# A change to a kernel

A Trainium2 kernel in raw Bass. Each change is traced through the code before it is run; then its result is given, and at the end why.

## The inputs

From the reference program:

~~~python
D_MODEL = 1024
BATCH = 1
SEQ = 256
DEPTH = 2
CHUNK = 64
N_MIXERS = 2
LRU_WIDTH = D_MODEL
LRU_BLOCKS = 8
LRU_BLOCK = LRU_WIDTH // LRU_BLOCKS
CONV_WIDTH = 4
LRU_C = 8.0
FOX_HEADS = 16
FOX_HEAD_DIM = D_MODEL // FOX_HEADS
Q_BLOCK = 2 * CHUNK
D_FF = 7 * D_MODEL // 2
N_EXPERTS = 8
TOP_K = 2
RMS_EPS = 1e-6
N_LRU = (DEPTH + 1) // 2
N_FOX = DEPTH // 2
N_DENSE = (DEPTH + 1) // 2
N_MOE = DEPTH // 2
kernel_name = "hybrid_rglru_fox_moe_trunk"
_drawn_inputs = setup_inputs
def setup_inputs(seed: int = 0) -> dict:
    key = jax.random.key(seed)
    ks = jax.random.split(key, 24)
    f32 = jnp.float32
    nrm = lambda k, shape, s: jax.random.normal(k, shape, f32) * s
    D = D_MODEL
    u = jax.random.uniform(ks[8], (N_LRU, LRU_WIDTH), f32, minval=0.9, maxval=0.999)
    a0 = u ** (1.0 / LRU_C)
    log_lambda = jnp.log(a0) - jnp.log1p(-a0)
    return {
        "x": nrm(ks[0], (BATCH, SEQ, D), 1.0),
        "norm_mix": 1.0 + nrm(ks[1], (DEPTH, D), 0.01),
        "norm_ffn": 1.0 + nrm(ks[2], (DEPTH, D), 0.01),
        "lru_w_in": nrm(ks[3], (N_LRU, D, 2 * LRU_WIDTH), D ** -0.5),
        "lru_conv_w": nrm(ks[4], (N_LRU, CONV_WIDTH, LRU_WIDTH), CONV_WIDTH ** -0.5),
        "lru_conv_b": nrm(ks[5], (N_LRU, LRU_WIDTH), 0.01),
        "lru_w_a": nrm(ks[6], (N_LRU, LRU_BLOCKS, LRU_BLOCK, LRU_BLOCK), LRU_BLOCK ** -0.5),
        "lru_b_a": nrm(ks[7], (N_LRU, LRU_WIDTH), 0.01),
        "lru_w_x": nrm(ks[9], (N_LRU, LRU_BLOCKS, LRU_BLOCK, LRU_BLOCK), LRU_BLOCK ** -0.5),
        "lru_b_x": nrm(ks[10], (N_LRU, LRU_WIDTH), 0.01),
        "lru_log_lambda": log_lambda,
        "lru_w_out": nrm(ks[11], (N_LRU, LRU_WIDTH, D), LRU_WIDTH ** -0.5),
        "fox_w_in": nrm(ks[12], (N_FOX, D, 4 * D + FOX_HEADS), D ** -0.5),
        "fox_b_f": jax.random.uniform(ks[13], (N_FOX, FOX_HEADS), f32, minval=1.0, maxval=6.0),
        "fox_q_gain": 1.0 + nrm(ks[14], (N_FOX, FOX_HEAD_DIM), 0.01),
        "fox_k_gain": 1.0 + nrm(ks[15], (N_FOX, FOX_HEAD_DIM), 0.01),
        "fox_w_out": nrm(ks[16], (N_FOX, D, D), D ** -0.5),
        "ffn_w_gate": nrm(ks[17], (N_DENSE, D, D_FF), D ** -0.5),
        "ffn_w_up": nrm(ks[18], (N_DENSE, D, D_FF), D ** -0.5),
        "ffn_w_down": nrm(ks[19], (N_DENSE, D_FF, D), D_FF ** -0.5),
        "moe_router": nrm(ks[20], (N_MOE, D, N_EXPERTS), D ** -0.5),
        "moe_w_gate": nrm(ks[21], (N_MOE, N_EXPERTS, D, D_FF), D ** -0.5),
        "moe_w_up": nrm(ks[22], (N_MOE, N_EXPERTS, D, D_FF), D ** -0.5),
        "moe_w_down": nrm(ks[23], (N_MOE, N_EXPERTS, D_FF, D), D_FF ** -0.5),
    }
def setup_inputs(seed=0):
    import zlib
    import numpy as np
    out = dict(_drawn_inputs(seed))
    spreads = {}
    factors = {'lru_b_a': 8.0, 'lru_b_x': 4.031, 'fox_q_gain': 4.012, 'fox_k_gain': 4.042}
    for name, (base, spread) in spreads.items():
        noise = np.random.default_rng([zlib.crc32(name.encode()), seed]).standard_normal(out[name].shape)
        drawn = base * np.exp(spread * noise) if base else spread * noise
        out[name] = __import__('jax').numpy.asarray(drawn.astype(out[name].dtype))
    for name, factor in factors.items():
        out[name] = (out[name] * factor).astype(out[name].dtype)
    return out
~~~

## The kernel

This version passes the check below. Parts that the changes do not touch are left out, as marked.

~~~python
from contextlib import ExitStack
import concourse.bass as bass
from concourse import mybir
P = 128
D = 1024
KT = D // P
T = 256
TT = T // P
F = 3584
CW = 512
UK = 4
FC = F // CW
H = 16
HD = D // H
E = 8
# ... lines 16 to 20 left out
HR = 3
RR = 7
FFN_UNITS = FC * 6
N_IN = 8
N_FFN = N_IN + 4
N_FOX = N_FFN + FFN_UNITS
N_FOXOUT = N_FOX + 16
N_MOE = N_FOXOUT + 4
EARLY = (N_MOE + FFN_UNITS - RR - 2, N_MOE + FFN_UNITS - RR - 1)
assert FFN_UNITS % HR == 0 and FFN_UNITS % RR == 0
# ... lines 31 to 38 left out
def down(c):
    return base(c + 1) + 4 if c < FC - 1 else FFN_UNITS - 2
PAIRS = 4
PAIR_W = [2 * CW, 2 * CW, 2 * CW, CW]
PAIR_U = [w // CW * 2 for w in PAIR_W]
def group_table(jobs):
    units, place = [], {}
    def stage(kind, p, steps):
# ... lines 47 to 49 left out
        for n in steps:
            for job in reversed(range(jobs)):
                place[kind, job, p, n] = len(units)
                units.append((job, "GUD".index(kind), row + n * tiles, col, width))
    for p in range(PAIRS):
        steps = range(PAIR_U[p])
        stage("G", p, steps)
        if p and jobs == 2:
            stage("D", p - 1, range(0, 2))
        stage("U", p, steps)
        if p:
            stage("D", p - 1, range(2 if jobs == 2 else 0, PAIR_U[p - 1]))
    stage("D", PAIRS - 1, range(PAIR_U[PAIRS - 1]))
    assert len(units) == jobs * FFN_UNITS == len(place)
    return units, place
# ... lines 65 to 76 stand in the diff
        return at(n, per, self.i)
    def twice(self, n):
        return at(n, 2, self.i)
    def unit(self, kind, job, p, n):
        return self.place[kind, job, p, n % PAIR_U[p]]
    def landed(self, pos):
        return at(16 * (pos // RR + 1), 16 * 2 * FFN_UNITS // RR, self.i)
FIRST_H = Group("H", N_MOE, 0)
SECOND_H = Group("H", N_MOE + FFN_UNITS, 1)
PAIRS_M = N_MOE + 2 * FFN_UNITS
LOOPS, LOOPS_MAX = 2, 7
NC = 4 + 2 * (LOOPS_MAX + 1)
def early_at(m, group):
    return EARLY.index(m) if group in (None, FIRST_H) and m in EARLY else None
def raw_place(m, group):
    first = group in (None, FIRST_H)
    if first and m < EARLY[0]:
        return m, m - RR
    return m - len(EARLY), m - RR - (len(EARLY) if first and m <= EARLY[-1] + RR else 0)
def hybrid_trunk(nc, x, norm_mix, norm_ffn, lru_w_in, lru_conv_w, lru_conv_b, lru_w_a, lru_b_a, lru_w_x, lru_b_x,
                 lru_log_lambda, lru_w_out, fox_w_in, fox_b_f, fox_q_gain, fox_k_gain, fox_w_out, ffn_w_gate,
                 ffn_w_up, ffn_w_down, moe_router, moe_w_gate, moe_w_up, moe_w_down, out):
    with ExitStack() as ctx:
        def sem(name):
            return ctx.enter_context(nc.semaphore(name))
        def sb(name, shape, dt=F32, where=None):
            return (where or ctx).enter_context(nc.sbuf_tensor(name, shape, dt))
        ps = ctx.enter_context(nc.psum_tensor("ps", [P, 8, CW], F32))
        raw = sb("raw", [P, RR, UK * CW])
        whi = sb("whi", [P, HR, UK * CW], F32R)
        wlo = sb("wlo", [P, HR, UK * CW], F32R)
        X = sb("X", [P, TT, D])
        with ExitStack() as r3:
            rows3 = sb("rows3", [P, 3 * D], where=r3)
        with ExitStack() as l3:
# ... lines 112 to 124 left out
        head_row = sb("head_row", [P, H], F32R)
# ... lines 126 to 133 left out
        mhalf = sb("mhalf", [P, H])
        PAR_CONVW, PAR_CONVB, PAR_BA, PAR_BX, PAR_LAM, PAR_MIX, PAR_FFN = 0, 32, 40, 48, 56, 64, 80
        GAIN = [PAR_MIX, PAR_FFN, PAR_MIX + KT, PAR_FFN + KT]
        wf = sb("wf", [P, KT, H])
        wf2 = sb("wf2", [P, KT, 2 * H], F32R)
        bf = sb("bf", [P, H])
        qkg = sb("qkg", [P, 2])
        fx = sb("fx", [P, 8, TT, H])
        nF = sb("nF", [P, TT, H])
# ... lines 143 to 154 left out
        with ExitStack() as a1:
# ... lines 156 to 163 left out
        with ExitStack() as a2:
# ... lines 165 to 167 left out
        with ExitStack() as a3:
# ... lines 169 to 174 left out
            with ExitStack() as k3:
                kT_hi = sb("kT_hi", [P, KT, T], F32R, where=k3)
                kT_lo = sb("kT_lo", [P, KT, T], F32R, where=k3)
            with ExitStack() as g3:
# ... lines 179 to 181 left out
        with ExitStack() as a4:
            with ExitStack() as h4:
                hn = sb("hn", [P, TT, D], where=h4)
            with ExitStack() as t4:
# ... lines 186 to 190 left out
            with ExitStack() as g4:
                gb = sb("gb", [P, D], where=g4)
            gt = sb("gt", [P, 2 * CW], where=a4)
            with ExitStack() as l4:
                gl = sb("gl", [P, 2 * CW], where=l4)
            gl_r = sb("gl_r", [P, 2 * CW], F32R, where=a4)
            S = sb("S", [P, TT, 2 * P], F32R, where=a4)
            ST = sb("ST", [P, 2, T], F32R, where=a4)
            tk = sb("tk", [P, 12, TT, E], where=a4)
            tv = sb("tv", [P, 8, TT], where=a4)
            with ExitStack() as e4:
                early_b = sb("early_b", [P, UK * CW], where=e4)
            aTl = sb("aTl", [P, 2, 2 * UK, P], F32R, where=a4)
# ... lines 204 to 209 stand in the diff
            cols = sb("cols", [P, 2 * TT, 2], where=a4)
            weight = sb("weight", [P, 2], where=a4)
        probs = [rows3[:, i * 12 * P:(i + 1) * 12 * P].rearrange("p (a k) -> p a k", k=P) for i in range(2)]
        qf = xpad[:, :, 0:T]
        early = [rows3[:, 0:UK * CW], early_b[:]]
        hTf_hi, hTf_lo = (h[:].rearrange("p k t -> p (k t)") for h in (hT_hi, hT_lo))
        xg_hi, xg_lo = (h[:, 0:D].rearrange("p (k s) -> p k s", s=P) for h in (hTf_hi, hTf_lo))
# ... lines 217 to 221 left out
        T_BANK = {"H": (2, 2), "HL": (0, 4)}
        landed = [sem(f"landed{i}") for i in range(RR)]
        hi_done = sem("hi_done")
        lo_done = sem("lo_done")
        used = sem("used")
        x_in, par_in, wax_in, small_in, gb_in = (sem(s) for s in ("x_in", "par_in", "wax_in", "small_in", "gb_in"))
        consts, pow_done, gx_done = sem("consts"), sem("pow_done"), sem("gx_done")
        par_T, xn_T, gate_r, gate_i, f_mm, f_cum, f_T, qk_T, scored, probs_T, pv_done, o_T, routed, slotted = (
            sem(s) for s in ("par_T", "xn_T", "gate_r", "gate_i", "f_mm", "f_cum", "f_T", "qk_T", "scored",
                             "probs_T", "pv_done", "o_T", "routed", "slotted"))
        sumsq, h_hi, lam_exp, small_hi, xp_in, gelu, sig_r, sig_i, a_exp, th_done, mult_done, z_hi = (
            sem(s) for s in ("sumsq", "h_hi", "lam_exp", "small_hi", "xp_in", "gelu", "sig_r", "sig_i", "a_exp",
                             "th_done", "mult_done", "z_hi"))
        f_silu, f_ahi, squared, f_exp, fT_hi_done, qk_hi, v_hi, g_sig, exped, pT_hi_done, o_hi, w_exp, hn_hi_done = (
            sem(s) for s in ("f_silu", "f_ahi", "squared", "f_exp", "fT_hi_done", "qk_hi", "v_hi", "g_sig",
                             "exped", "pT_hi_done", "o_hi", "w_exp", "hn_hi_done"))
        chain, par_done, ms_done, xn_done, h_lo, conv_done, lam_neg, lam_done, small_lo, m2_done, z_done, z_lo = (
            sem(s) for s in ("chain", "par_done", "ms_done", "xn_done", "h_lo", "conv_done", "lam_neg", "lam_done",
                             "small_lo", "m2_done", "z_done", "z_lo"))
        x_done, f_act, f_alo, f_neg, f_log, f_negF, fT_lo_done, ssq_done, qn_done, qk_lo, v_lo, nmax = (
            sem(s) for s in ("x_done", "f_act", "f_alo", "f_neg", "f_log", "f_negF", "fT_lo_done", "ssq_done",
                             "qn_done", "qk_lo", "v_lo", "nmax"))
        pT_lo_done, o_done, o_lo, hn_done, hn_lo_done, picked, w_diff, blocks, zeros, edges, qkg_done, const_r = (
            sem(s) for s in ("pT_lo_done", "o_done", "o_lo", "hn_done", "hn_lo_done", "picked", "w_diff", "blocks",
                             "zeros", "edges", "qkg_done", "const_r"))
        m_T, m_TS, m_gat = (sem(s) for s in ("m_T", "m_TS", "m_gat"))
        m_scat = [sem(f"m_scat{j}") for j in range(2)]
        m_yhi, m_silu, m_thi, m_ST, m_xh = (sem(s) for s in ("m_yhi", "m_silu", "m_thi", "m_ST", "m_xh"))
        m_ylo, m_acc, m_act, m_tlo, m_S, m_xl, m_col, m_fin = (
            sem(s) for s in ("m_ylo", "m_acc", "m_act", "m_tlo", "m_S", "m_xl", "m_col", "m_fin"))
        l_gcopy, l_gsum, l_silu, l_ucopy, l_usum, l_act, l_T, l_thi, l_tlo = (
            sem(s) for s in ("l_gcopy", "l_gsum", "l_silu", "l_ucopy", "l_usum", "l_act", "l_T", "l_thi", "l_tlo"))
        out_done, sumsq_v, par_in2 = sem("out_done"), sem("sumsq_v"), sem("par_in2")
        early_in = [sem(f"early_in{i}") for i in range(len(EARLY))]
        def unit_of(w, rows, col):
# ... lines 257 to 282 left out
        par_loads = [(par_rows[r0:r0 + n, :], src) for r0, n, src in (
# ... lines 284 to 288 left out
        def _(sp):
            for t in range(TT):
                sp.dma_start(X[:, t], x[0, t * P:(t + 1) * P, :]).then_inc(x_in, 16)
            for load in par_loads[4:]:
                sp.dma_start(*load).then_inc(par_in2, 16)
            for n, (w, rows, col) in enumerate(front_units()):
                if n >= RR:
                    sp.wait_ge(lo_done, n - RR + 1)
                sp.dma_start(raw[:, n % RR].rearrange("p (k n) -> p k n", k=UK), unit_of(w, rows, col)
                             ).then_inc(landed[n % RR], 16)
                if n == 4:
                    sp.dma_start(wax[:, 0], lru_w_a[0].rearrange("h i j -> i h j")).then_inc(wax_in, 16)
                    sp.dma_start(wax[:, 1], lru_w_x[0].rearrange("h i j -> i h j")).then_inc(wax_in, 16)
            def expert_load(group, i, experts):
                job, matrix, row, col, width = group.table[i]
                tiles = UK * CW // width
                src = expert_w[matrix][bass.ds(experts[job], 1), row * P:(row + tiles) * P, col:col + width].rearrange(
                    "o (k p) n -> p (o k) n", p=P)
                m = group.m0 + i
                n = early_at(m, group)
                if n is not None:
# ... lines 310 to 316 stand in the diff
                expert_load(FIRST_H, i, (0,))
            sp.wait_ge(probs_T, 12)
            expert_load(FIRST_H, EARLY[0] - N_MOE, (0,))
            for i in (5, 6):
                expert_load(FIRST_H, i, (0,))
            sp.wait_ge(o_T, 4)
            expert_load(FIRST_H, EARLY[1] - N_MOE, (0,))
            for i in range(7, FFN_UNITS):
                if N_MOE + i not in EARLY:
                    expert_load(FIRST_H, i, (0,))
            def expert_at(col):
                return sp.value_load(ids[0:1, col], min_val=0, max_val=E - 1)
            sp.wait_ge(blocks, 1)
            second = expert_at(slice(2, 3))
            for i in range(FFN_UNITS):
                expert_load(SECOND_H, i, (second,))
            loops = sp.value_load(nblk_i[0:1, 0:1], min_val=LOOPS, max_val=LOOPS_MAX)
            with sp.Fori(0, loops) as n:
                group = Group("HL", PAIRS_M, 2, n)
                experts = tuple(expert_at(bass.ds(n * 2 + 4 + job, 1)) for job in range(2))
                for i in range(2 * FFN_UNITS):
                    expert_load(group, i, experts)
            experts = tuple(expert_at(bass.ds(loops * 2 + 4 + job, 1)) for job in range(2))
            for i in range(2 * FFN_UNITS):
                expert_load(Group("HL", PAIRS_M, 2, loops), i, experts)
            for n in range(4):
                j, t = n // 2, n % 2
                sp.wait_ge(m_fin, j + 1)
                sp.dma_start(out[0, t * P:(t + 1) * P, j * CW:(j + 1) * CW], X[:, t, j * CW:(j + 1) * CW]
                             ).then_inc(out_done, 16)
            sp.wait_ge(out_done, 64)
        @block.gpsimd
        def _(pool):
# ... lines 350 to 369 left out
            pool.dma_start(wf[:], fox_w_in[0][:, 4 * D:4 * D + H].rearrange("(k p) h -> p k h", p=P)
# ... lines 371 to 395 left out
            pool.memset(weight[:], 0.0).then_inc(zeros, 1)
            rms_pow(3)
        @block.scalar
        def _(act):
            nxt = [0]
            def hi_to(n, group=None):
                first = 0 if group is None else group.m0
# ... lines 403 to 408 stand in the diff
                        act.wait_ge(early_in[n_early], 16)
                    else:
                        pos = raw_place(m, group)[0]
# ... lines 412 to 419 stand in the diff
                    act.wait_ge(sumsq, r)
                nc.scalar.activation(junk[:], X[:, 0, :], ACT.Square, accum_out=ss[:, 2 * r:2 * r + 1]
                                     ).then_inc(sumsq, 1)
            def stream_squares(r, half):
                for t in range(TT):
                    act.wait_ge(x_done, 2 * r - 1 + half)
                    act.wait_ge(sumsq, 4 * r - 6 + 2 * half + t)
                    nc.scalar.activation(junk[:, 0:CW], X[:, t, half * CW:(half + 1) * CW], ACT.Square,
                                         accum_out=ssh[:, r % 2, half, t:t + 1]).then_inc(sumsq, 1)
            def transposed_hi(r):
                for k in range(KT):
                    act.wait_ge(xn_T, 4 * r + k // 2 + 1)
                    nc.scalar.activation(hT_hi[:, k], ps[:, k // 2, (k % 2) * T:(k % 2 + 1) * T], ACT.Copy,
# ... lines 433 to 443 left out
            for ch in range(2):
                hi_to(2 * ch + 3)
                act.wait_ge(used, 2 * ch + 2)
                for i in range(2):
                    bank = 4 + 2 * ch + i
                    nc.scalar.activation(xpad[:, 4 * ch + 2 * i:4 * ch + 2 * i + 2, CONV - 1:],
                                         ps[:, bank].rearrange("p (c t) -> p c t", t=T), ACT.Copy).then_inc(xp_in, 1)
            for ch in range(2):
                hi_to(6 + ch)
                for ready, done, dst, par0, bank0 in ((gate_r, sig_r, rg, PAR_BA, 4), (gate_i, sig_i, gi, PAR_BX, 6)):
                    for i in range(4):
                        c = 4 * ch + i
                        act.wait_ge(ready, 2 * (c // 2) + 2)
                        nc.scalar.activation(dst[:, c], ps[:, bank0 + i // 2, (i % 2) * T:(i % 2 + 1) * T],
                                             ACT.Sigmoid, bias=par[:, par0 + c:par0 + c + 1]).then_inc(done, 1)
# ... lines 459 to 468 left out
            for ch in range(2):
                act.wait_ge(used, 2 * ch + 6)
# ... lines 471 to 473 left out
            for g in range(2):
                act.wait_ge(z_done, g + 1)
                nc.scalar.activation(hT_hi[:, 4 * g:4 * g + 4], yb[:, 4 * g:4 * g + 4], ACT.Copy).then_inc(z_hi, 1)
# ... lines 477 to 480 left out
            nc.scalar.activation(wf2[:, :, 0:H], wf[:], ACT.Copy).then_inc(small_hi, 1)
            nc.scalar.activation(rw2[:, :, 0:E], rw[:], ACT.Copy).then_inc(small_hi, 1)
# ... lines 483 to 486 left out
            for c in range(FC):
                hi_to(N_FFN + base(c) + 3)
                act.wait_ge(used, N_FFN + base(c) + 2)
# ... lines 490 to 495 left out
                nc.scalar.activation(fT_hi[:, c % 2], sil[:], ACT.Copy).then_inc(f_ahi, 1)
# ... lines 497 to 500 left out
            for cc in range(5):
# ... lines 502 to 504 left out
                act.wait_ge(used, m + 1)
# ... lines 506 to 512 left out
                else:
                    for t in range(TT):
                        nc.scalar.activation(V_hi[:, t, 0:CW], ps[:, bank + t], ACT.Copy,
# ... lines 516 to 519 left out
                if cc == 4:
                    act.wait_ge(f_T, 1)
                    nc.scalar.activation(nFT[0:H, :], ps[0:H, 4, 0:T], ACT.Copy).then_inc(fT_hi_done, 1)
                if 1 <= cc <= 4:
# ... lines 524 to 526 left out
                    nc.scalar.activation(dst.rearrange("p c t -> p (c t)"),
                                         ps[:, 2 * q:2 * q + 2].rearrange("p b n -> p (b n)"), ACT.Copy,
# ... lines 529 to 540 left out
            def probs_hi(*rounds):
                for r in rounds:
# ... lines 543 to 545 left out
                    nc.scalar.activation(pT_hi[:, r % 2].rearrange("p a k -> p (a k)"),
                                         ps[:, 3 * (r // 3 % 2) + r % 3], ACT.Copy).then_inc(pT_hi_done, 1)
            def late_values_hi():
                act.wait_ge(used, N_FOX + 14)
                for t in range(TT):
                    nc.scalar.activation(V_hi[:, t, CW:D], ps[:, 6 + t], ACT.Copy, scale=rstd[:, 4 + t:5 + t]
                                         ).then_inc(v_hi, 1)
            def gate_sigmoid(half):
                act.wait_ge(used, N_FOX + 12 + 4 * half)
# ... lines 555 to 557 left out
            def outputs_T_hi(*rounds):
                for r in rounds:
                    act.wait_ge(o_T, r + 1)
                    nc.scalar.activation(qT_hi[:, 2 * r:2 * r + 2].rearrange("p k t -> p (k t)"), ps[:, O_BANKS[r]],
                                         ACT.Copy).then_inc(o_hi, 1)
# ... lines 563 to 592 left out
            for t in range(TT):
                act.wait_ge(hn_done, t + 1)
                nc.scalar.activation(hn_hi[:, t], hn[:, t], ACT.Copy).then_inc(hn_hi_done, 1)
# ... lines 596 to 601 left out
            def gathered_hi(group):
                act.wait_ge(m_gat, group.nth(1, 2))
                if group.jobs == 1:
                    nc.scalar.activation(xg_hi[:].rearrange("p k s -> p (k s)"), both(4), ACT.Copy).then_inc(m_xh, 1)
                else:
                    nc.scalar.activation(xg_hi[:], pair_view()[:, :, 0:P], ACT.Copy)
                    nc.scalar.activation(xl[:, :, 0:HD], pair_view()[:, :, P:P + HD], ACT.Copy).then_inc(m_xh, 1)
            def gathered_lo(group):
                act.wait_ge(m_gat, group.nth(2, 2))
                if group.jobs == 1:
                    nc.scalar.activation(xg_lo[:].rearrange("p k s -> p (k s)"), both(6), ACT.Copy).then_inc(m_xl, 1)
                else:
                    nc.scalar.activation(xg_lo[:], pair_view()[:, :, 0:P], ACT.Copy)
                    nc.scalar.activation(xl[:, :, HD:P], pair_view()[:, :, P:P + HD], ACT.Copy).then_inc(m_xl, 1)
            def y_to_hi(job, done, weighed):
                act.wait_ge(used, done)
                act.wait_ge(m_ST, weighed)
                nc.scalar.activation(y_hi[job], both(2 * job), ACT.Copy, scale=weight[:, job:job + 1]
                                     ).then_inc(m_yhi, 1)
            def silu(group, p):
                act.wait_ge(used, group.units(group.unit("G", 0, p, -1) + 1))
                nc.scalar.activation(gt[:, 0:PAIR_W[p]], both(4, PAIR_W[p]), ACT.Silu).then_inc(m_silu, 1)
# ... lines 624 to 629 stand in the diff
                act.wait_ge(used, group.units(group.unit(kind, 1, p, -1) + 1))
                nc.scalar.activation(gl_lo[:, 0:PAIR_W[p]],
                                     ps[HD:P, 6:8].rearrange("p b n -> p (b n)")[:, 0:PAIR_W[p]], ACT.Copy
                                     ).then_inc(l_gcopy if kind == "G" else l_ucopy, 1)
            def light_silu(group, p):
                act.wait_ge(l_gsum, group.light(p + 1, PAIRS))
                nc.scalar.activation(gl[0:HD, 0:PAIR_W[p]],
                                     ps[0:HD, 6:8].rearrange("p b n -> p (b n)")[:, 0:PAIR_W[p]], ACT.Silu
                                     ).then_inc(l_silu, 1)
            def light_T_hi(group, p):
                n = PAIR_W[p] // P
                act.wait_ge(l_T, group.light(p + 1, PAIRS))
                nc.scalar.activation(aTl[:, p % 2, 0:n, 0:HD],
                                     both(6 if p else 2).rearrange("p (a s) -> p a s", s=P)[:, 0:n, 0:HD], ACT.Copy
                                     ).then_inc(l_thi, 1)
            def selection_T(group):
                act.wait_ge(m_TS, group.nth(1))
                if group.jobs == 2:
                    act.wait_ge(m_scat[1], group.nth(0))
                else:
                    act.wait_ge(zeros, 3)
                nc.scalar.activation(ST[:, 0:group.jobs].rearrange("p j t -> p (j t)"), ps[:, 0, 0:group.jobs * T],
                                     ACT.Copy)
                nc.scalar.activation(weight[:, 0:group.jobs], ps[:, 1, 0:3 * group.jobs:3], ACT.Copy
                                     ).then_inc(m_ST, 1)
            def gathered(group, following):
                gathered_hi(following)
                hi_to(group.jobs * FFN_UNITS - 1, group)
                nxt[0] = 0
# ... lines 659 to 661 left out
            def single(group, following, converted):
                nxt[0] = converted
                hi_to(2, group)
                if group is SECOND_H:
                    y_to_hi(0, group.units(0), group.nth(0))
                for p in range(PAIRS):
# ... lines 668 to 676 left out
            def pair(group, following):
                unit = group.unit
                nxt[0] = 2
                y_to_hi(1, group.units(-1), group.nth(0))
                hi_to(3, group)
                y_to_hi(0, group.units(0), group.nth(0))
                for p in range(PAIRS):
# ... lines 684 to 709 left out
                if following is None:
                    hi_to(2 * FFN_UNITS - 1, group)
                else:
                    gathered(group, following)
            gathered_hi(FIRST_H)
            gathered_lo(FIRST_H)
            single(FIRST_H, SECOND_H, HR)
            single(SECOND_H, Group("HL", PAIRS_M, 2), 2)
            act.wait_ge(blocks, 1)
            loops = act.value_load(nblk_i[0:1, 0:1], min_val=LOOPS, max_val=LOOPS_MAX)
            with act.Fori(0, loops) as n:
                pair(Group("HL", PAIRS_M, 2, n), Group("HL", PAIRS_M + 2 * FFN_UNITS, 3, n))
            last = Group("HL", PAIRS_M, 2, loops)
            pair(last, None)
            y_to_hi(1, last.units(2 * FFN_UNITS - 1), last.nth(1))
            y_to_hi(0, last.units(2 * FFN_UNITS), last.nth(1))
        @block.tensor
        def _(pe):
            mm = nc.tensor.matmul
            def tokens_unit(m, b, src, k0, tiles, dst, first, last, steps=range(UK)):
                pe.wait_ge(lo_done, at(m + 1, FFN_UNITS, b))
                for k in steps:
                    for t in range(tiles):
                        hi, lo = src(k0 + k, t)
                        mm(dst(t), hi, whi[:, m % HR, k * CW:(k + 1) * CW], start=first and k == 0, stop=False)
                        mm(dst(t), hi, wlo[:, m % HR, k * CW:(k + 1) * CW], start=False, stop=False)
                        ins = mm(dst(t), lo, whi[:, m % HR, k * CW:(k + 1) * CW], start=False, stop=last and k == UK - 1)
                    if k == UK - 1:
                        ins.then_inc(used, 1)
            def weights_unit(m, bank, half):
                pe.wait_ge(lo_done, m + 1)
                for c in range(4):
                    dst = ps[:, bank + c // 2, (c % 2) * T:(c % 2 + 1) * T]
                    for k in range(UK):
                        kk = half * UK + k
                        wh, wl = (w[:, m % HR, k * CW + c * P:k * CW + (c + 1) * P] for w in (whi, wlo))
                        mm(dst, wh, hT_hi[:, kk], start=half == 0 and k == 0 and c % 2 == 0, stop=False,
                           skip_group_check=True)
                        mm(dst, wh, hT_lo[:, kk], start=False, stop=False, skip_group_check=True)
                        ins = mm(dst, wl, hT_hi[:, kk], start=False, stop=half == 1 and k == UK - 1,
                                 skip_group_check=True)
                ins.then_inc(used, 1)
            def transposes(src, done, banks=(0, 1, 2, 3), k0=0):
                for n, bank in enumerate(banks):
                    for k in range(2):
                        for t in range(TT):
                            ins = nc.tensor.transpose(ps[:, bank, k * T + t * P:k * T + (t + 1) * P],
                                                      src(t, k0 + 2 * n + k), ident[:])
                    ins.then_inc(done, 1)
# ... lines 759 to 772 left out
            def lru_gates(ch):
                for g, (bank0, done, read) in enumerate(((4, gate_r, sig_r), (6, gate_i, sig_i))):
                    for i in range(4):
# ... lines 776 to 780 left out
                        mm(ps[:, bank0 + i // 2, (i % 2) * T:(i % 2 + 1) * T], wax[:, g, c], xc[:, c],
                           start=i % 2 == 0, stop=True, skip_group_check=True).then_inc(done, 1)
# ... lines 783 to 823 left out
            def qk_transposes(q):
                pe.wait_ge(qn_done, q + 1)
                src = xn[:, q % 2].rearrange("p (t n) -> p t n", t=TT)
# ... lines 827 to 985 left out
            for k in range(KT):
                pe.wait_ge(h_lo, 24 + k + 1)
                for t in range(TT):
                    hi, lo = of_hT(k, t)
                    for n, a in enumerate((hi, lo)):
                        ins = mm(ps[:, 7, t * 2 * E:(t + 1) * 2 * E], a, rw2[:, k],
# ... lines 992 to 994 left out
            def keep_busy(count):
                for n in range(count):
                    mm(ps[:, 4 + n % 2], ident_r[:], hT_hi[:, 0:2].rearrange("p k t -> p (k t)"), start=True,
# ... lines 998 to 1001 left out
            mm(ps[:, 7, 32:32 + E], upper[:], sel[:, 0], start=True, stop=True, skip_group_check=True)
            mm(ps[:, 7, 40:40 + E], ones[:], sel[:, 0], start=False, stop=False, skip_group_check=True)
            mm(ps[:, 7, 40:40 + E], upper[:], sel[:, 1], start=False, stop=True, skip_group_check=True)
            mm(ps[:, 7, 64:64 + E], ones[:], sel[:, 0], start=False, stop=False, skip_group_check=True)
            mm(ps[:, 7, 64:64 + E], ones[:], sel[:, 1], start=False, stop=True,
               skip_group_check=True).then_inc(slotted, 1)
            keep_busy(4)
            def gather(group, part):
                pe.wait_ge(m_S, group.nth(1))
                h, wide = (hn_hi, hn_lo)[part], group.jobs * P
                per = CW // wide
                for k in range(KT):
                    bank = 4 + k // per + (2 * part if group.jobs == 1 else 0)
                    for t in range(TT):
                        ins = mm(ps[:, bank, k % per * wide:(k % per + 1) * wide], h[:, t, k * P:(k + 1) * P],
                                 S[:, t, 0:wide], start=k % per == 0 and t == 0, stop=t == 1, skip_group_check=True)
                ins.then_inc(m_gat, 1)
            def scatter(jobs, j):
                for t in range(TT):
                    for job in jobs:
                        for q, y in enumerate((y_hi[job], y_lo[job])):
                            ins = mm(ps[:, 2 * j + t], ST[:, job, t * P:(t + 1) * P], y[:, j * CW:(j + 1) * CW],
                                     start=job == jobs[0] and q == 0, stop=job == jobs[-1] and q == 1)
                ins.then_inc(m_scat[j], 1)
            def selection_transposes(group):
                for job in range(group.jobs):
                    for t in range(TT):
                        mm(ps[:, 0, job * T + t * P:job * T + (t + 1) * P], S[:, t, job * P:(job + 1) * P],
                           ident_r[:], start=job == 0 and t == 0, stop=True, skip_group_check=True)
                for job in range(group.jobs):
                    for t in range(TT):
                        ins = mm(ps[:, 1, 2 * job:2 * job + 2], S[:, t, job * P:(job + 1) * P].bitcast(F32),
                                 cols[:, TT + t], start=job == 0 and t == 0, stop=t == 1, skip_group_check=True)
                ins.then_inc(m_TS, 1)
            def act_transposes(group, p):
                bank = T_BANK[group.kinds][p > 0]
                pe.wait_ge(m_act, group.nth(p + 1, PAIRS))
# ... lines 1039 to 1041 left out
                ins.then_inc(m_T, 1)
            def light_transposes(group, p):
                pe.wait_ge(l_act, group.light(p + 1, PAIRS))
# ... lines 1045 to 1047 left out
                ins.then_inc(l_T, 1)
            def light_sum(group, kind, p):
                copied, summed = (l_gcopy, l_gsum) if kind == "G" else (l_ucopy, l_usum)
                pe.wait_ge(copied, group.light(p + 1, PAIRS))
                for h in range(PAIR_W[p] // CW):
                    ins = mm(ps[:, 6 + h], shift[HD:P], gl_lo[:, h * CW:(h + 1) * CW], start=False, stop=True,
                             skip_group_check=True)
# ... lines 1055 to 1062 stand in the diff
                        cols = slice(k * width + h * CW, k * width + (h + 1) * CW)
                        mm(ps[:, bank + h], hi, whi[:, slot, cols], start=first and k == 0, stop=False)
                        mm(ps[:, bank + h], hi, wlo[:, slot, cols], start=False, stop=False)
                        ins = mm(ps[:, bank + h], lo, whi[:, slot, cols], start=False, stop=last and k == tiles - 1)
# ... lines 1067 to 1079 stand in the diff
                row = group.table[i][2]
                edge = (n == 0, n == PAIR_U[p] - 1)
                if job == 0:
                    bank = 6 if kind == "U" and group.jobs == 1 else 4
                    heavy_unit(group, i, lambda k: (xg_hi[:, row + k], xg_lo[:, row + k]), bank, *edge)
                else:
                    light_unit(group, i, lambda k: xl[:, row + k], 6, *edge)
# ... lines 1087 to 1093 stand in the diff
            def single(group, following):
                pe.wait_ge(m_xh, group.nth(1))
                pe.wait_ge(m_xl, group.nth(1))
                for p in range(PAIRS):
                    if p:
                        pe.wait_ge(m_silu, group.nth(p, PAIRS))
                    for n in range(PAIR_U[p]):
# ... lines 1101 to 1103 left out
                    if p == 0 and group is SECOND_H:
# ... lines 1105 to 1108 left out
                    if p:
                        pe.wait_ge(m_act, group.nth(p, PAIRS))
                    for n in range(PAIR_U[p]):
                        half_unit(group, "U", 0, p, n)
                        if p == 0 and n == 1:
                            if group is SECOND_H:
# ... lines 1115 to 1118 left out
                    if p:
                        pe.wait_ge(m_tlo, group.nth(p, PAIRS))
                        for n in range(PAIR_U[p - 1]):
# ... lines 1122 to 1124 left out
                            if p == PAIRS - 1 and n == 2:
                                gather(following, 0)
                pe.wait_ge(m_tlo, group.nth(PAIRS, PAIRS))
                for n in range(PAIR_U[PAIRS - 1]):
                    down_unit(group, 0, PAIRS - 1, n)
                    if n == 0:
                        if following.jobs == 2:
                            pe.wait_ge(m_xh, following.nth(1))
                        gather(following, 1)
            def pair(group, following):
                pe.wait_ge(m_xh, group.nth(1))
                pe.wait_ge(m_xl, group.nth(1))
                for p in range(PAIRS):
                    for n in range(PAIR_U[p]):
                        if p and n == 0:
                            pe.wait_ge(*((l_act, group.light(1, PAIRS)) if p == 1 else (l_tlo, group.light(p, PAIRS))))
                        half_unit(group, "G", 1, p, n)
                        if p and n == 0:
                            pe.wait_ge(*((m_act, group.nth(1, PAIRS)) if p == 1 else (m_tlo, group.nth(p, PAIRS))))
                        if p == 1 and n == 0:
                            pe.wait_ge(m_ST, group.nth(1))
# ... lines 1146 to 1150 left out
                    if p == 0:
                        light_sum(group, "G", 0)
                        pe.wait_ge(m_ylo, group.twice(3))
                        pe.wait_ge(m_ST, group.nth(0))
                        scatter((1, 0), 0)
                    else:
                        pe.wait_ge(l_tlo, group.light(p, PAIRS))
                        down_unit(group, 1, p - 1, 0)
                        light_sum(group, "G", p)
                        pe.wait_ge(m_tlo, group.nth(p, PAIRS))
# ... lines 1161 to 1163 left out
                    for n in range(PAIR_U[p]):
                        if n == 0:
                            pe.wait_ge(l_silu, group.light(p + 1, PAIRS))
                        half_unit(group, "U", 1, p, n)
                        if n == 0:
                            pe.wait_ge(m_silu, group.nth(p + 1, PAIRS))
# ... lines 1170 to 1184 left out
                pe.wait_ge(l_tlo, group.light(PAIRS, PAIRS))
                pe.wait_ge(m_tlo, group.nth(PAIRS, PAIRS))
                if following is not None:
                    gather(following, 0)
                down_unit(group, 1, PAIRS - 1, 0)
                down_unit(group, 0, PAIRS - 1, 0)
                if following is not None:
                    pe.wait_ge(m_xh, following.nth(1))
                    gather(following, 1)
                down_unit(group, 1, PAIRS - 1, 1)
                down_unit(group, 0, PAIRS - 1, 1)
            pe.wait_ge(hn_hi_done, 2)
            gather(FIRST_H, 0)
            pe.wait_ge(hn_lo_done, 2)
            gather(FIRST_H, 1)
            single(FIRST_H, SECOND_H)
            single(SECOND_H, Group("HL", PAIRS_M, 2))
            pe.wait_ge(blocks, 1)
            loops = pe.value_load(nblk_i[0:1, 0:1], min_val=LOOPS, max_val=LOOPS_MAX)
            with pe.Fori(0, loops) as n:
                pair(Group("HL", PAIRS_M, 2, n), Group("HL", PAIRS_M + 2 * FFN_UNITS, 3, n))
            last = Group("HL", PAIRS_M, 2, loops)
            pair(last, None)
            pe.wait_ge(m_ST, last.nth(1))
            for job in (1, 0):
                pe.wait_ge(m_ylo, last.twice(5 - job))
                for j in range(2):
                    for t in range(TT):
                        for q, y in enumerate((y_hi[job], y_lo[job])):
                            ins = mm(ps[:, 4 + 2 * j + t], ST[:, job, t * P:(t + 1) * P], y[:, j * CW:(j + 1) * CW],
                                     start=job == 1 and q == 0, stop=job == 0 and q == 1)
                    if job == 0:
                        ins.then_inc(m_scat[j], 1)
        @block.vector
        def _(dve):
            links = [0]
            def link(ins):
                links[0] += 1
                ins.then_inc(chain, 1)
                dve.wait_ge(chain, links[0])
            nxt = [0]
            def lo_to(n, group=None):
                first = 0 if group is None else group.m0
# ... lines 1228 to 1237 stand in the diff
                nc.vector.tensor_tensor_reduce(xn[:, 1], X[:, 1], X[:, 1], 1.0, 0.0, ALU.mult, ALU.add,
                                               ss[:, 2 * r + 1:2 * r + 2]).then_inc(sumsq_v, 1)
                dve.wait_ge(sumsq, r + 1)
                dve.wait_ge(sumsq_v, r + 1)
                nc.vector.tensor_scalar(ms[:, 2 * r:2 * r + 2], ss[:, 2 * r:2 * r + 2], 1.0 / D, EPS, ALU.mult, ALU.add
                                        ).then_inc(ms_done, 1)
# ... lines 1244 to 1299 left out
            for ch in range(2):
                lo_to(2 * ch + 3)
                cs = range(4 * ch, 4 * ch + 4)
                for w in range(CONV):
                    for c in cs:
                        src = xpad[:, c, w:w + T]
                        scale = par[:, PAR_CONVW + 8 * w + c:PAR_CONVW + 8 * w + c + 1]
                        if w == 0:
                            dve.wait_ge(xp_in, c // 2 + 1)
                            ins = nc.vector.tensor_scalar(xc[:, c], src, scale, par[:, PAR_CONVB + c:PAR_CONVB + c + 1],
                                                          ALU.mult, ALU.add)
                        else:
                            ins = nc.vector.scalar_tensor_tensor(out=xc[:, c], in0=src, scalar=scale, in1=xc[:, c],
# ... lines 1313 to 1315 left out
                        elif c == cs[-1]:
# ... lines 1317 to 1348 left out
            nc.vector.tensor_tensor(head_row[:], ident[:, 0:H], ident[:, 32:32 + H], ALU.add).then_inc(const_r, 1)
# ... lines 1350 to 1356 left out
            for j in range(2):
                lo_to(N_IN + 2 * j + 3)
                dve.wait_ge(used, N_IN + 2 * j + 2)
                add_to_x(2 * j, j)
                if j == 0:
                    dve.wait_ge(small_hi, 2)
                    nc.vector.tensor_tensor(wf2[:, :, H:], wf[:], wf2[:, :, 0:H].bitcast(F32), ALU.subtract
# ... lines 1364 to 1370 left out
            for c in range(FC):
                lo_to(N_FFN + base(c) + 5)
                dve.wait_ge(used, N_FFN + base(c) + 4)
# ... lines 1374 to 1380 left out
            for j in range(2):
                lo_to(N_FOX + j)
                dve.wait_ge(used, N_FOX - 1 + j)
# ... lines 1384 to 1399 left out
            for cc in range(5):
# ... lines 1401 to 1421 left out
                if cc == 0:
                    dve.wait_ge(f_mm, 1)
                    for part in range(2):
                        for t in range(TT):
                            c0 = (2 * t + part) * H
# ... lines 1427 to 1515 left out
            for j in range(2):
                lo_to(N_MOE + j)
                dve.wait_ge(used, N_FOXOUT + j + 3)
# ... lines 1519 to 1591 left out
            def expert_lists():
                dve.wait_ge(zeros, 1)
                heavy, light = ranked[:, 0:5, 0:5], ranked[:, 0:5, 5:E]
# ... lines 1595 to 1607 left out
            def one_hot(col, group, jobs):
                dve.wait_ge(m_TS, group.nth(1))
                nc.vector.tensor_copy(cols[:], tab[:, 0:2 * TT, col]).then_inc(m_col, 1)
                dve.wait_ge(m_col, group.nth(2))
# ... lines 1612 to 1623 left out
            def accumulate(j, group):
                dve.wait_ge(m_scat[j], group.nth(0))
                xj = X[:, :, j * CW:(j + 1) * CW]
                nc.vector.tensor_tensor(xj, ps[:, 2 * j:2 * j + 2], xj, ALU.add).then_inc(m_acc, 1)
            def product(group, p):
                n, bank = PAIR_W[p], 6 if group.jobs == 1 else 4
                dve.wait_ge(used, group.units(group.unit("U", 0, p, -1) + 1))
                dve.wait_ge(m_silu, group.nth(p + 1, PAIRS))
                nc.vector.tensor_tensor(gt[:, 0:n], gt[:, 0:n], both(bank, n), ALU.mult).then_inc(m_act, 1)
            def act_T_lo(group, p):
                n, bank = PAIR_W[p], T_BANK[group.kinds][p > 0]
                dve.wait_ge(m_thi, group.nth(p + 1, PAIRS))
# ... lines 1636 to 1638 left out
            def light_product(group, p):
                n = PAIR_W[p]
                dve.wait_ge(l_usum, group.light(p + 1, PAIRS))
                dve.wait_ge(l_silu, group.light(p + 1, PAIRS))
# ... lines 1643 to 1645 left out
            def light_T_lo(group, p):
                n = PAIR_W[p] // P
                dve.wait_ge(l_thi, group.light(p + 1, PAIRS))
# ... lines 1649 to 1723 left out
            for j in range(2):
                dve.wait_ge(m_scat[j], last.nth(1))
# ... lines 1726 to 1748 left out
~~~

## The check

Each version is built for the chip and then run in the instruction-level simulator with its race detector on. The run must end, and the outputs must be finite and agree with the reference within bounds. A version can fail by a data race, a semaphore race, a deadlock, NaN or inf, wrong values, a read of memory that it has not written, or a refusal by the build. The simulator fills memory that was never written with NaN and refuses most reads of bytes that still belong to an earlier tile. The race detector takes semaphore waits and drains, with what follows from them, as order. Queue order serves between TensorE's matmuls and transposes, except in the row-tile case below; on another engine it does not order a compute instruction's write after an earlier compute instruction's read, whatever the distance. It also counts as data races, when nothing orders them, two engines on one PSUM bank and 32-partition quadrant, reads included; two matmuls from different row tiles of one tiling mode into one bank and quadrant; and two Pool instructions in which different Q7 cores both read or both write the same 16 partitions, the cores being counted from each operand's start partition. A wait on an engine's compute instruction covers its earlier compute instructions. Most reads of SBUF or PSUM bytes last written under another tensor's name are refused, padding included.

## Change 1, to the kernel above

~~~diff
--- before.py
+++ after.py
@@ -65,12 +65,24 @@
 TABLES = {"H": group_table(1), "HL": group_table(2)}
 def at(count, per, i):
     return count if i is None else i * per + count
+DIRECT = {"H": (), "HL": tuple(TABLES["HL"][1]["D", 0, p, 2] for p in range(PAIRS - 1))}
 class Group:
     def __init__(self, kinds, first, groups, i=None):
         self.kinds, self.jobs, self.i, self.m0, self.g0 = kinds, len(kinds), i, first, groups
         self.table, self.place = TABLES[kinds]
+        self.direct = DIRECT[kinds]
+        self.c0 = first - len(DIRECT["HL"]) * max(0, groups - 2)
     def units(self, n):
         return at(self.m0 + n, 2 * FFN_UNITS, self.i)
+    def converted(self, n):
+        return n - sum(d < n for d in self.direct)
+    def done(self, n):
+        return at(self.c0 + self.converted(n), 2 * FFN_UNITS - len(DIRECT["HL"]), self.i)
+    def slot(self, n):
+        return (self.c0 + self.converted(n)) % HR
+    def slot_free(self, n):
+        c = self.converted(n) - HR
+        return self.units(c + 1 if c < 0 else next(u for u in range(len(self.table)) if self.converted(u + 1) > c) + 1)
     def nth(self, n, per=1):
         return at(per * self.g0 + n, per, self.i)
     def light(self, n, per=1):
@@ -204,6 +216,8 @@
             srt = sb("srt", [P, 2, E], where=a4)
             order = sb("order", [P, E, E], where=a4)
             vals = sb("vals", [P, 6, E], where=a4)
+            with ExitStack() as w4:
+                aT_whole = sb("aT_whole", [P, 2 * P], where=w4)
             prod = sb("prod", [P, 6, E, E], where=a4)
             ranked = sb("ranked", [P, 6, E], where=a4)
             tab = sb("tab", [P, 5, NC], where=a4)
@@ -310,7 +324,11 @@
                     sp.dma_start(early[n].rearrange("p (k n) -> p k n", k=tiles), src).then_inc(early_in[n], 16)
                 else:
                     pos, before = raw_place(m, group)
-                    sp.wait_ge(lo_done, group.units(before + 1 - group.m0))
+                    freed = before - group.m0
+                    if freed % len(group.table) in group.direct:
+                        sp.wait_ge(used, group.units(freed + 1))
+                    else:
+                        sp.wait_ge(lo_done, group.done(freed + 1))
                     sp.dma_start(raw[:, pos % RR].rearrange("p (k n) -> p k n", k=tiles), src
                                  ).then_inc(landed[pos % RR], 16)
             for i in range(5):
@@ -403,6 +421,9 @@
                 last = N_MOE + HR - 1 if group is None else first + group.jobs * FFN_UNITS - 1
                 while first + nxt[0] <= min(first + n, last):
                     m = first + nxt[0]
+                    if group is not None and nxt[0] in group.direct:
+                        nxt[0] += 1
+                        continue
                     n_early = early_at(m, group)
                     if n_early is not None:
                         src = early[n_early]
@@ -412,8 +433,9 @@
                         src = raw[:, pos % RR]
                         act.wait_ge(landed[pos % RR], (group or FIRST_H).landed(pos))
                     if m >= HR:
-                        act.wait_ge(used, (group or FIRST_H).units(m - HR + 1 - (group or FIRST_H).m0))
-                    nc.scalar.activation(whi[:, m % HR], src, ACT.Copy).then_inc(hi_done, 1)
+                        act.wait_ge(used, m - HR + 1 if group is None else group.slot_free(nxt[0]))
+                    nc.scalar.activation(whi[:, m % HR if group is None else group.slot(nxt[0])], src, ACT.Copy
+                                         ).then_inc(hi_done, 1)
                     nxt[0] += 1
             def squares(r):
                 if r:
@@ -624,6 +646,8 @@
             def act_T_hi(group, p):
                 bank = T_BANK[group.kinds][p > 0]
                 act.wait_ge(m_T, group.nth(p + 1, PAIRS))
+                if group.jobs == 2 and p < PAIRS - 1:
+                    nc.scalar.activation(aT_whole[:], ps[:, bank + 1, 0:2 * P], ACT.Copy)
                 nc.scalar.activation(aT_hi[:, p % 2].rearrange("p a s -> p (a s)")[:, 0:PAIR_W[p]],
                                      both(bank, PAIR_W[p]), ACT.Copy).then_inc(m_thi, 1)
             def light_copy(group, kind, p):
@@ -1055,8 +1079,8 @@
                 ins.then_inc(summed, 1)
             def heavy_unit(group, i, src, bank, first, last):
                 tiles, width = UK * CW // group.table[i][4], group.table[i][4]
-                slot = (group.m0 + i) % HR
-                pe.wait_ge(lo_done, group.units(i + 1))
+                slot = group.slot(i)
+                pe.wait_ge(lo_done, group.done(i + 1))
                 for k in range(tiles):
                     hi, lo = src(k)
                     for h in range(width // CW):
@@ -1067,13 +1091,22 @@
                 ins.then_inc(used, 1)
             def light_unit(group, i, src, bank, first, last):
                 tiles, width = UK * CW // group.table[i][4], group.table[i][4]
-                slot = (group.m0 + i) % HR
-                pe.wait_ge(lo_done, group.units(i + 1))
+                slot = group.slot(i)
+                pe.wait_ge(lo_done, group.done(i + 1))
                 for k in range(tiles):
                     for h in range(width // CW):
                         cols = slice(k * width + h * CW, k * width + (h + 1) * CW)
                         mm(ps[:, bank + h], src(k), whi[:, slot, cols], start=first and k == 0, stop=False)
                         ins = mm(ps[:, bank + h], src(k), wlo[:, slot, cols], start=False, stop=last and k == tiles - 1)
+                ins.then_inc(used, 1)
+            def whole_unit(group, i, p):
+                pos = raw_place(group.m0 + i, group)[0]
+                pe.wait_ge(landed[pos % RR], group.landed(pos))
+                pe.wait_ge(m_thi, group.nth(p + 1, PAIRS))
+                for k in range(2):
+                    for h in range(2):
+                        ins = mm(ps[:, h], aT_whole[:, k * P:(k + 1) * P],
+                                 raw[:, pos % RR, k * D + h * CW:k * D + (h + 1) * CW], start=False, stop=False)
                 ins.then_inc(used, 1)
             def half_unit(group, kind, job, p, n):
                 i = group.unit(kind, job, p, n)
@@ -1087,7 +1120,9 @@
             def down_unit(group, job, p, n):
                 i = group.unit("D", job, p, n)
                 edge = (p == 0 and n == 0, p == PAIRS - 1 and n == PAIR_U[p] - 1)
-                if job == 0:
+                if i in group.direct:
+                    whole_unit(group, i, p)
+                elif job == 0:
                     heavy_unit(group, i, lambda k: (aT_hi[:, p % 2, 2 * n + k], aT_lo[:, p % 2, 2 * n + k]), 0, *edge)
                 else:
                     light_unit(group, i, lambda k: aTl[:, p % 2, 2 * n + k], 2, *edge)
@@ -1228,10 +1263,14 @@
                 last = N_MOE + HR - 1 if group is None else first + group.jobs * FFN_UNITS - 1
                 while first + nxt[0] <= min(first + n, last):
                     m = first + nxt[0]
-                    dve.wait_ge(hi_done, m + 1 if group is None else group.units(nxt[0] + 1))
+                    if group is not None and nxt[0] in group.direct:
+                        nxt[0] += 1
+                        continue
+                    slot = m % HR if group is None else group.slot(nxt[0])
+                    dve.wait_ge(hi_done, m + 1 if group is None else group.done(nxt[0] + 1))
                     n_early = early_at(m, group)
                     src = raw[:, raw_place(m, group)[0] % RR] if n_early is None else early[n_early]
-                    nc.vector.tensor_tensor(wlo[:, m % HR], src, whi[:, m % HR].bitcast(F32),
+                    nc.vector.tensor_tensor(wlo[:, slot], src, whi[:, slot].bitcast(F32),
                                             ALU.subtract).then_inc(lo_done, 1)
                     nxt[0] += 1
             def mean_squares(r):
~~~

### Trace

1. The hunks in order.
 - `DIRECT`, `Group`: three units of an "HL" group are marked direct; `converted`, `done`, `slot`, `slot_free` and `c0` are added.
 - `aT_whole`: [P, 256] F32, 1024 B per partition, in its own stack `w4`, just before `prod`.
 - SP `expert_load`: the release of a raw slot is by `used` or by `lo_done`.
 - ACT `hi_to`: skips direct units; new `whi` slot and new `used` wait.
 - ACT `act_T_hi`: an extra copy of PSUM `bank + 1` into `aT_whole`.
 - PE heavy and light units: new slot and count; new `whole_unit`, which reads `raw`; `down_unit` dispatches to it.
 - DVE `lo_to`: skips, new slot and count.

2. The table. FFN_UNITS = 42, PAIR_U = [4,4,4,2], and job 1 comes before job 0. For p=0, G is 0..7 and U is 8..15. For p=1, G is 16..23, D0 steps 0,1 are 24..27, U is 28..35, and D0 steps 2,3 are 36..39, so ("D",0,0,2) is 37. For p=2, D1 steps 2,3 are 60..63, giving 61. For p=3, G is 64..67, D2 steps 0,1 are 68..71, U is 72..75, D2 steps 2,3 are 76..79, giving 77; D3 is 80..83. The direct set is (37, 61, 77).

3. Do the conversion counts stay aligned? An HL group now converts 81 units. `done(84)` is c0 + 81 + 81·i, and the following group made with groups=3 has c0 = PAIRS_M + 84 − 3, the same number. H groups have no direct units and c0 = first. Both producers skip the same units: in `hi_to` and `lo_to` the `continue` stands before the increment. `done(nxt + 1)` for unit 38 is c0 + 39 − 1 = c0 + 38, the 38th conversion. The counts agree.

4. The `whi` and `wlo` slots: `(c0 + converted(n)) % HR`. 81 % 3 = 0, so a slot does not depend on the loop trip, and PAIRS_M + 81 has the same residue as PAIRS_M. For H groups it equals the old `m % HR`, so FIRST_H continues the first three units converted with group None.

5. Does `slot_free` name the right last reader? Unit 0: c = −3, so `units(-2)`, that is, unit 81 of the previous group is used. Units 81..83 are all converted, so negative c is exact, also after SECOND_H. Unit 38: converted 37, c = 34, u = 34, `units(35)`. Unit 40: converted 39, c = 36; `converted(37)` = 37 > 36, so u = 36. Unit 41: c = 37; `converted(38)` = 37 fails, `converted(39)` = 38 passes, so u = 38. The direct unit is never picked. PE waits `lo_done` before each use, so the same `used` wait also covers DVE's reads of `whi`.

6. The release of `raw`. Unit 44: freed = 37, direct, so SP waits `used >= units(38)`; the only reader of that slot is PE's `whole_unit`, whose last matmul makes the increment. Unit 45: freed = 38, `done(39)` = c0 + 38, the conversion of unit 38. Unit 0: freed = −7, −7 % 84 = 77, direct, so `used >= units(-6)`. On later trips that is unit 77 of the trip before. On the first trip it is SECOND_H's unit 35, which was converted; PE used it only after `lo_done`, which follows `hi_done`, so ACT's and DVE's reads are covered too. Unit 1: freed = −6, `done(-5)`; the previous group's count through unit 78 is 79 − 3 = 76 = 81 − 5. This agrees.

7. `landed` on PE. `raw_place` gives pos = m − 2, and 84 is a multiple of 7, so the slot is fixed and `landed(pos)` advances by 192 per trip, 12 DMAs per slot. Can a later DMA's increment meet this wait? The next load of that slot waits for `used` of this unit, and the earlier one was released through `lo_done`. Each wait therefore has its own increments; the full 16 is what the Trainium skill requires in its DMA page.

8. Deadlock? SP stalls on unit 44 until PE has used 37, with units 38..43 already issued. ACT converting 44 needs c = 43 − 3 = 40, unit 41 used, which is later than 37 anyway. For unit 0 of the next group, ACT needs unit 81 used, again later than 77. PE's wait on `m_thi` for p was passed in substance when D step 0 waited for `m_tlo`. No cycle forms.

9. The contents. `aT_hi` flattens a and s from `both(bank, ...)`; a = 4, 5 for n = 2 are columns 512..767, which are bank + 1, columns 0:256: exactly the new copy. PAIR_W is 1024 for p < 3. `whole_unit` takes `k*D + h*CW`, the same layout as `k * width + h * CW` at D's width 1024 (`2 * n + k` shows two tiles per unit). Destination banks 0 and 1 and `start=False`, `stop=False` match the edges: n = 2 is neither the first nor the last. Both operands are F32, as in `S.bitcast(F32)` with `cols`; 512 moving columns and a 128-column stationary are legal. Full fp32 products do not lose against the three-term split.

10. The PSUM bank. ACT's new read stands after `m_T` and before the copy that carries `m_thi`; DVE's `act_T_lo` waits `m_thi`, and a wait on a compute instruction covers the engine's earlier compute instructions. For p=0 banks 0,1 hold the transposes and for p>0 banks 4,5; PE re-enters them behind `m_tlo`. No new pair of engines meets on a bank.

11. `aT_whole` against `prod`. `w4` closes before `prod` (1536 B) is allocated, so the two may share bytes, as `early_b` and `aTl` do; no space is added. Does ranking on `prod` still run when ACT writes? The first `aT_whole` write follows `m_T`, which follows `m_act` from the HL product on DVE, after all of DVE's earlier instructions. ACT also waits `blocks` before the loop. The lines that use `prod` are left out; the printed ones show it beside the routing tensors. PE reads `aT_whole` only after ACT wrote it under that name.

12. One buffer, three rounds: can `act_T_hi(p)` overwrite it before `whole_unit(p-1)` has read it? ACT waits `m_T` for p, an increment on PE after `act_transposes(p)`. If that call follows down step 2 of p − 1, the PE queue closes it, since matmuls complete in program order by the Trainium skill's TensorE page. The table puts step 2 directly after U of p, while the transposes need `m_act` from the product of that U. The deciding lines 1170 to 1184 are left out; nothing printed puts the transposes first. Between groups, unit 77 precedes the next group's p=0 transposes on PE.

13. Weighing: counts, slots, releases and contents all agree on the first, middle and last trips. The riskiest new access is ACT's rewrite of the single `aT_whole`, closed by `act.wait_ge(m_T, group.nth(p + 1, PAIRS))` with PE's order, subject to the unseen placement. The forecast is a pass.

Verdict before the run: it passes the check (chance of passing: 77 in 100).

### Result

The version passed the check. It also gave the right result on a Trainium2 chip.

## Why change 1 passed

A near version failed with a data race:

~~~text
PsumBankConflict: PSUM bank conflict (core 0): DVE READ(ps) and the earlier Activation READ(ps) both use PSUM bank 1, partitions 0-31, and nothing orders them: the earlier instruction is Activation instruction #390 and engine DVE is only synchronized with Activation instructions through #389.
Prior Instruction I-2733 : ACT Activation out=[dt.float32@aT_whole_set:[[256, 128], [1, 256]]] in=[dt.float32@ps_set+512:[[4096, 128], [1, 256]], 0, 1, 0] func=ActivationFunctionType.Copy  update:S[m_twhole]++1
[cut]
~~~

From that version to this one:

~~~diff
--- before.py
+++ after.py
@@ -259,5 +259,5 @@
             sem(s) for s in ("pT_lo_done", "o_done", "o_lo", "hn_done", "hn_lo_done", "picked", "w_diff", "blocks",
                              "zeros", "edges", "qkg_done", "const_r"))
-        m_T, m_TS, m_gat, m_twhole = (sem(s) for s in ("m_T", "m_TS", "m_gat", "m_twhole"))
+        m_T, m_TS, m_gat = (sem(s) for s in ("m_T", "m_TS", "m_gat"))
         m_scat = [sem(f"m_scat{j}") for j in range(2)]
         m_yhi, m_silu, m_thi, m_ST, m_xh = (sem(s) for s in ("m_yhi", "m_silu", "m_thi", "m_ST", "m_xh"))
@@ -647,8 +647,8 @@
                 bank = T_BANK[group.kinds][p > 0]
                 act.wait_ge(m_T, group.nth(p + 1, PAIRS))
+                if group.jobs == 2 and p < PAIRS - 1:
+                    nc.scalar.activation(aT_whole[:], ps[:, bank + 1, 0:2 * P], ACT.Copy)
                 nc.scalar.activation(aT_hi[:, p % 2].rearrange("p a s -> p (a s)")[:, 0:PAIR_W[p]],
                                      both(bank, PAIR_W[p]), ACT.Copy).then_inc(m_thi, 1)
-                if group.jobs == 2 and p < PAIRS - 1:
-                    nc.scalar.activation(aT_whole[:], ps[:, bank + 1, 0:2 * P], ACT.Copy).then_inc(m_twhole, 1)
             def light_copy(group, kind, p):
                 act.wait_ge(used, group.units(group.unit(kind, 1, p, -1) + 1))
@@ -1103,5 +1103,5 @@
                 pos = raw_place(group.m0 + i, group)[0]
                 pe.wait_ge(landed[pos % RR], group.landed(pos))
-                pe.wait_ge(m_twhole, group.light(p + 1, PAIRS - 1))
+                pe.wait_ge(m_thi, group.nth(p + 1, PAIRS))
                 for k in range(2):
                     for h in range(2):
~~~

The easiest place to break was the extra PSUM read in `act_T_hi`. ACT now reads `ps[:, bank + 1, 0:2 * P]`, and DVE's `act_T_lo` reads the same banks after `dve.wait_ge(m_thi, group.nth(p + 1, PAIRS))`. In this version the copy into `aT_whole` is issued before the activation that carries `.then_inc(m_thi, 1)`. By the check's stated rule, a wait on an engine's compute instruction covers its earlier compute instructions, so DVE's wait covers both ACT reads, and PE's wait on `m_thi` in `whole_unit` covers the write of `aT_whole`.

The near version issued the copy after that activation and signalled it with `m_twhole`, on which the shown hunk has only PE wait. DVE was released one instruction too early: the message says it is "only synchronized with Activation instructions through #389", while the copy is #390, and both read PSUM bank 1, partitions 0-31. Bank 1 is `bank + 1` for p = 0, where `T_BANK["HL"]` gives 0.

The deciding rule, that two engines reading one bank and quadrant unordered is a conflict, stands in the check and the message; the PSUM page also measures ScalarE-read with VectorE-read raising `PSUM_COLLISION` on trn2. The near version on a chip: not run.

The trace in hindsight. Step 10 decided it: the read stands "before the copy that carries `m_thi`", which is what the near version lacked.

Step 5 holds on a recount. The condition is `converted(u + 1) > c`; for unit 41 `converted(41)` is 40, so c = 37, and the first u that passes is 38, with `converted(39)` = 38.

Step 12 rested on left-out lines, the place of `act_transposes` in `pair`; step 11 on the unseen uses of `prod`. The pass settles both for the simulator's runs.

To carry over. When an engine gains another read of a PSUM bank that a second engine reads later, check that the read is issued no later than the instruction whose semaphore that second engine waits on.
